# A change to a kernel

A Trainium2 kernel in Tile. Each change is traced through the code before it is run; then its result is given, and at the end why.

## The inputs

From the reference program:

~~~python
D_MODEL = 1024
BATCH = 1
SEQ = 512
DEPTH = 2
HEAD_DIM = 64
A_HEADS = 8
A_KV_HEADS = 2
A_GROUP = A_HEADS // A_KV_HEADS
A_WINDOW = 128
A_BLOCK = 128
A_BAND_BLOCKS = 3
B_HEADS = 8
GRID_W = 64
B_MAX_ROWS = 8
B_WIN_C = 16
B_QBLOCK_C = 16
B_KBAND_C = 32
FFN_HIDDEN = -(-8 * D_MODEL // (3 * 256)) * 256
ROPE_THETA = 10000.0
EPS = 1e-6
NEG = -1e30
A_Q_W = A_HEADS * HEAD_DIM
A_KV_W = A_KV_HEADS * HEAD_DIM
B_W = B_HEADS * HEAD_DIM
IN_WIDTHS = [A_Q_W, A_KV_W, A_KV_W, B_W, B_W, B_W, D_MODEL, D_MODEL]
IN_COLS = sum(IN_WIDTHS)
IN_SPLITS = np.cumsum(IN_WIDTHS)[:-1].tolist()
kernel_name = "hybrid_window_gqa_neighbourhood_encoder"
_drawn_inputs = setup_inputs
def setup_inputs(seed: int = 0) -> dict:
    key = jax.random.key(seed)
    ks = jax.random.split(key, 16)
    f32 = jnp.float32
    def w(k, shape, fan_in):
        return jax.random.normal(k, shape, f32) * (fan_in ** -0.5)
    def gain(k, shape):
        return 1.0 + 0.02 * jax.random.normal(k, shape, f32)
    return {
        "x": jax.random.normal(ks[0], (BATCH, SEQ, D_MODEL), f32),
        "positions": jnp.arange(SEQ, dtype=jnp.int32),
        "attn_norm_g": gain(ks[1], (DEPTH, D_MODEL)),
        "w_in": w(ks[2], (DEPTH, D_MODEL, IN_COLS), D_MODEL),
        "q_norm_a": gain(ks[3], (DEPTH, HEAD_DIM)),
        "k_norm_a": gain(ks[4], (DEPTH, HEAD_DIM)),
        "sink_a": 0.5 * jax.random.normal(ks[5], (DEPTH, A_HEADS), f32),
        "q_norm_b": gain(ks[6], (DEPTH, HEAD_DIM)),
        "k_norm_b": gain(ks[7], (DEPTH, HEAD_DIM)),
        "rel_bias_b": 0.1 * jax.random.normal(ks[8], (DEPTH, B_HEADS, 2 * B_MAX_ROWS - 1, 2 * B_WIN_C - 1), f32),
        "w_proj_a": w(ks[9], (DEPTH, A_Q_W, D_MODEL), A_Q_W),
        "w_proj_b": w(ks[10], (DEPTH, B_W, D_MODEL), B_W),
        "w_out": w(ks[11], (DEPTH, D_MODEL, D_MODEL), D_MODEL),
        "ffn_norm_g": gain(ks[12], (DEPTH, D_MODEL)),
        "w_gate": w(ks[13], (DEPTH, D_MODEL, FFN_HIDDEN), D_MODEL),
        "w_up": w(ks[14], (DEPTH, D_MODEL, FFN_HIDDEN), D_MODEL),
        "w_down": w(ks[15], (DEPTH, FFN_HIDDEN, D_MODEL), FFN_HIDDEN),
    }
def setup_inputs(seed=0):
    import zlib
    import numpy as np
    out = dict(_drawn_inputs(seed))
    spreads = {}
    factors = {'attn_norm_g': 8.0,
     'q_norm_a': 8.0,
     'k_norm_a': 8.0,
     'sink_a': 8.0,
     'q_norm_b': 8.0,
     'k_norm_b': 8.0,
     'rel_bias_b': 4.87,
     'ffn_norm_g': 2.762}
    for name, (base, spread) in spreads.items():
        noise = np.random.default_rng([zlib.crc32(name.encode()), seed]).standard_normal(out[name].shape)
        drawn = base * np.exp(spread * noise) if base else spread * noise
        out[name] = __import__('jax').numpy.asarray(drawn.astype(out[name].dtype))
    for name, factor in factors.items():
        out[name] = (out[name] * factor).astype(out[name].dtype)
    return out
~~~

## The kernel

This version passes the check below. Parts that the changes do not touch are left out, as marked.

~~~python
import bisect
from contextlib import ExitStack
import numpy as np
import concourse.bacc as bacc
import concourse.bass as bass
import concourse.tile as tile
from concourse import mybir
from concourse._compat import with_exitstack
from concourse.bass_utils import run_bass_kernel_spmd
F32 = mybir.dt.float32
F32R = mybir.dt.float32r
I32 = mybir.dt.int32
# ... lines 13 to 15 left out
P = 128
S = 512
D = 1024
DEPTH = 2
HD = 64
NB = S // P
# ... lines 22 to 28 stand in the diff
BACKLOG = 1.0
XLOG = 6.0
# ... lines 31 to 63 left out
    half, qcol = (i // 64)[:, None], (23 - 8 * (i // 64) - i % 8)[:, None]
# ... lines 65 to 73 left out
class Layout:
    WORDS = 1 << 22
    def __init__(self):
        self.dry = True
        self.kinds, self.starts, self.sizes, self.uses = [], [], [], []
        self.choices, self.at, self.count, self.top = [], 0, 0, 0
# ... lines 80 to 103 left out
    def pack(self):
        starts = [0] * len(self.sizes)
        self.slack = {}
        for kind in ARENAS:
            live = [i for i, k in enumerate(self.kinds) if k == kind and self.uses[i] is not None]
            u = np.array([self.uses[i] for i in live])
            size = np.array([self.sizes[i] for i in live])
            span = u[:, 1] - u[:, 0]
            orders = [
                np.lexsort((-span, -size)),
                np.argsort(-span * size, kind="stable"),
                np.argsort(-span, kind="stable"),
# ... lines 116 to 122 stand in the diff
            for i, x in zip(live, at):
# ... lines 124 to 135 stand in the diff
                free = (words if j is None else at[j]) - x
                if size[i] <= free < room:
                    best, room = x, free
# ... lines 139 to 148 stand in the diff
            rest = np.zeros(n)
            for i in np.argsort(u[:, 0], kind="stable"):
                meet = (u[:, 1] >= u[i, 0]) & (u[i, 1] >= u[:, 0])
                meet[i] = False
# ... lines 153 to 165 left out
                at[i], rest[i] = best, most
        return np.histogram(rest, (-1e9, 0, 0.5, 1, 2, 3, SLACK, 1e9))[0].tolist()
# ... lines 168 to 185 stand in the diff
    def buf(shape, dtype=F32):
        n = int(np.prod(shape))
        x = lay.place(n, dtype)
        t = arenas[dtype][:, x : x + n]
        if len(shape) == 2:
            t = t.rearrange("p (a b) -> p a b", b=shape[1])
        elif len(shape) == 3:
            t = t.rearrange("p (a b c) -> p a b c", b=shape[1], c=shape[2])
        return t
    def name_of(ap):
# ... lines 196 to 205 stand in the diff
    ready = {}
    HOPS = {("pe", "dve"): 0.2, ("pe", "act"): 0.2, ("dve", "pe"): 0.26, ("act", "pe"): 0.3, ("dve", "dve"): 0.115, ("act", "act"): 0.12}
    def at_(tensor, key):
        t, by = ready.get(tensor, (0.0, key))
        return t + HOPS.get((by, key), 0.0 if by == key else 0.15)
    def cost(eng, name, o, aps):
        n = max(x.free_size() for x in aps) / 1000.0
        in_psum = any(x.space == PS for x in aps[1:])
        if eng == "pe":
            cols = aps[2].free_size()
# ... lines 216 to 232 left out
    steps = [0]
# ... lines 234 to 239 left out
        def __init__(self, eng, key):
            self.eng, self.key = eng, key
# ... lines 242 to 270 left out
    V = Engine(nc.vector, "dve")
    A = Engine(nc.scalar, "act")
    G = Engine(nc.gpsimd, "pool")
    Q = Engine(nc.sync, "dma")
    AQ = Engine(nc.scalar, "dma")
    GQ = Engine(nc.gpsimd, "dma")
    class Slots:
        def __init__(self, n):
            self.free = [0.0] * n
# ... lines 280 to 284 left out
    class Need:
        def __init__(self, eng="dve", tiles=(), slots=(), keys=(), backlog=BACKLOG):
            self.eng, self.slots, self.keys, self.backlog = eng, slots, keys, backlog
            self.names = [name_of(t) for t in tiles] if lay.dry else []
        def met(self, slack):
            return lay.choose(lambda: self.is_met(slack))
        def is_met(self, slack):
            now = clock["pe"] + slack
            if any(k not in done for k in self.keys) or any(not x.free for x in self.slots):
                return False
            if self.eng == "any":
                return min(clock["dve"], clock["act"]) <= now + BACKLOG
            if self.eng == "pe":
                by = now - MARGIN if slack == 0.0 else now
                if any(min(x.free) > now for x in self.slots):
                    return False
            else:
                by = max(now, clock[self.eng]) + LOOK
                if clock[self.eng] > now + self.backlog:
                    return False
            return all(at_(n, self.eng) <= by for n in self.names)
    chains, done = [], set()
    def spawn(gen, after=None):
        c = [gen, Need()]
        if after is None:
            chains.append(c)
        else:
            chains.insert(chains.index(after) + 1, c)
        return c
# ... lines 314 to 337 left out
    UNIT = 3 * 0.2268
    pos = [0.0]
    due = []
    def at_pos(t, f):
        bisect.insort(due, (t, len(seq), f))
        seq.append(0)
    seq = []
    def soon(f, after=0.1):
        at_pos(pos[0] + after, f)
    def tick(dt):
        pos[0] += dt
        while due and due[0][0] <= pos[0]:
# ... lines 350 to 355 stand in the diff
        i = len(plan)
        plan.append((n, width, src))
        if on_engines:
            at_pos(total[0] - LEAD_R, lambda: w_raw(i))
            at_pos(total[0] - LEAD_P, lambda: w_parts(i))
        else:
            at_pos(total[0] - LEAD_H + later_h, lambda: w_load(i))
            at_pos(total[0] - LEAD_L + later_l, lambda: w_low(i))
        total[0] += units * UNIT
    def plan_pair(w, col, parts, row0=0, **kw):
# ... lines 366 to 369 left out
    def plan_token(w, cols):
        for k0 in range(0, KD, 2):
            at, src = 0, []
            for c, n in cols:
                src.append((at, w[P * k0 : P * k0 + 2 * P, c : c + n]))
# ... lines 375 to 380 stand in the diff
        for q in range(QUADS):
            ms = [("m", q, w, m) for w in ("w_gate", "w_up") for m in ORDER]
            ds = [("d", *groups[q], c) for c in range(KD)]
            for i, m in enumerate(ms):
                steps.append(m)
                if ds and i >= (1 if q else 5):
                    steps.append(ds.pop(0))
        return steps + [("d", *groups[-1], c) for c in range(KD)]
    quads = {}
# ... lines 390 to 417 stand in the diff
        raws[i] = buf([n1, n2])
        Q.dma_start(raws[i], ap.rearrange("(k p) n -> p k n", p=P))
    def w_parts(i):
        n1, n2, _ = plan[i]
# ... lines 422 to 426 left out
        n1, n2, ((_, ap),) = plan[i]
# ... lines 428 to 437 left out
        raw, h, lo = raws[k // 2][:, k % 2], highs[k // 2][:, k % 2], lows[k // 2][:, k % 2]
# ... lines 439 to 447 left out
    def w_low(i):
        if i not in lows:
            n1, n2, src = plan[i]
# ... lines 451 to 457 left out
    def w_take():
        i = used[0]
        used[0] += 1
        w_load(i)
        w_low(i)
        return [(highs[i][:, k], lows[i][:, k]) for k in range(plan[i][0])]
    def low_by_transfer(lo, src, h):
# ... lines 465 to 490 stand in the diff
                yield Need(keys=[(self, m)], backlog=XLOG)
                self.sums(m)
                yield Need("act", [self.source(m)])
# ... lines 494 to 497 left out
        def source(self, m):
            return {1: self.a11, 2: self.a12, 3: self.a12, 4: self.a22, 5: self.s1, 6: self.a11, 7: self.a21}[m]
        def sums(self, m):
            add = lambda o, x, y: V.tensor_tensor(o, x, y, ALU.add)
            if m == 5:
                add(self.s1, self.a21, self.a22)
            elif m == 6:
                add(self.a21, self.a11, self.a21)
                add(self.a11, self.s1, self.a11)
# ... lines 507 to 519 stand in the diff
            self.parts[m] = h, lo
    for l in range(DEPTH):
        w_in = a["w_in"][l]
        plan_token(w_in, [(QA0, 512)])
        plan_pair(w_in, KA0, KD, later_l=4.0 if l == 0 else 0.0)
# ... lines 525 to 539 left out
    def gsplit(src, hi, lo, scale=None, eng=None):
# ... lines 541 to 549 left out
        for _ in gsplit(*args, **kw):
            pass
    def mm(ps, l_, r_, start, stop):
        T.matmul(ps, l_, r_, start=start, stop=stop, skip_group_check=True)
# ... lines 554 to 563 left out
    magic = cp.tile([P, 32], I32, tag="magic", name="magic")
# ... lines 565 to 571 stand in the diff
    G.memset(vec2, 0.0)
# ... lines 573 to 603 left out
    for i, n in enumerate(("q_norm_a", "k_norm_a")):
        GQ.dma_start(gqa[:, i], a[n].rearrange("l d -> (l d)").unsqueeze(0).to_broadcast([P, DEPTH * HD]))
    snk = cp.tile([P, DEPTH, 8], F32, tag="snk", name="snk")
# ... lines 607 to 613 stand in the diff
        c = 8 * (norm // 2) + k
        return vec2T[:, 16 + c : 17 + c] if norm % 2 else vecT[:, c : c + 1]
    xT = [buf([S]) for _ in range(KD)]
    nsnk = cp.tile([P, DEPTH, 8], F32, tag="nsnk", name="nsnk")
    gb = cp.tile([P, DEPTH], F32, tag="gb", name="gb")
    def chain_tables():
        yield Need("dve", [posi], keys=["x2"])
# ... lines 621 to 627 stand in the diff
        at_slots.give(clock["dve"])
        posf = vec2T[:, 64:68]
        V.scalar_tensor_tensor(gb, vec2T[:, 0:2], HD ** -0.5, vec2T[:, 2:4], ALU.mult, ALU.mult)
# ... lines 631 to 659 left out
        yield Need(keys=["trig"])
# ... lines 661 to 683 left out
    class Norm:
        def __init__(self, i):
            self.i = i
            self.xh = [buf([S], F32R) for _ in range(KD)]
            self.xl = [buf([S], F32R) for _ in range(KD)]
            self.acc = None
        def chunk(self, k):
# ... lines 691 to 696 left out
            if k == KD - 1:
                done.add(f"acc{self.i}")
        def chain(self):
# ... lines 700 to 706 stand in the diff
            V.tensor_scalar(ms[:, :NB], ps[:, :NB], 1.0 / D, EPS, ALU.mult, ALU.add)
            at_slots.give(clock["dve"])
            self.rst = cp.tile([P, NB], F32, tag="rstd", name=nm("rstd"), bufs=2)
            rsqrt(self.rst, ms[:, :NB], NB)
# ... lines 711 to 717 stand in the diff
            V.tensor_copy(self.rows, ps)
# ... lines 719 to 725 stand in the diff
            for j in range(2):
                c = slice(P * j, P * j + P)
                for k in range(n):
                    kk = k0 + k
                    hi, lo = wk[k]
                    mm(ps[j], hi[:, c], xh[kk], kk == 0, False)
                    mm(ps[j], hi[:, c], xl[kk], False, False)
                    mm(ps[j], lo[:, c], xh[kk], False, kk == parts - 1)
                    tick(UNIT)
                    if kk == parts - 1:
# ... lines 736 to 742 stand in the diff
        for k0 in range(0, KD, 2):
            wk = w_take()
            order = [(b, k) for b in range(NB) for k in range(2)]
# ... lines 746 to 797 left out
    def rope(raw, f, tab, b, nh, res):
# ... lines 799 to 804 left out
        for half in range(2):
# ... lines 806 to 814 left out
        res.append(t1)
    TOP, BOT = slice(0, HD), slice(HD, P)
# ... lines 817 to 829 stand in the diff
                T.transpose(ps[:, 448 - P * b : 576 - P * b], t, rev)
# ... lines 831 to 838 left out
    def q_parts(tiles, col, res, scale=None):
        yield Need("pe", tiles, [at_slots])
        ps = turned(tiles, col, ident) if scale is None else turned_back(tiles, col)
        halves = []
        for own, other in HALVES:
# ... lines 844 to 852 left out
    def k_parts(tiles, col, perm, res, in_a=False):
        dst, src = (by_columns, held) if in_a else (lambda t: t, lambda t: t)
        yield Need("pe", tiles, [at_slots])
        ps = turned(tiles, col, perm)
        halves = []
        for own, other in HALVES:
# ... lines 859 to 864 left out
        for (own, other), (kh, kl) in zip(HALVES, res[-2:]):
# ... lines 866 to 873 left out
        lo, hi = span(j)
# ... lines 875 to 877 left out
    STEPS_A = (
# ... lines 879 to 885 left out
    STEPS_B = (
# ... lines 887 to 899 left out
    def keys_a(k, j):
        lo = P * span(j)[0]
        return k[:, lo : lo + width(j)]
    def head(g, q, k, v, bias, perm, init, sink, o_dst, in_a, key):
        kh, kl = k
        steps_, keys = (STEPS_A, keys_a) if in_a else (STEPS_B, keys_b)
# ... lines 906 to 908 left out
        for j in range(NB):
            yield Need("pe", [q, kh, kl], [at_slots, sb_slots])
# ... lines 911 to 917 stand in the diff
            pr.append(sb)
# ... lines 919 to 932 left out
        for j in range(NB):
# ... lines 934 to 936 left out
            else:
                V.tensor_scalar(pr[j], pr[j], rec[:, j : j + 1], None, ALU.mult)
        po = None
        for i, (turns, n, products, ends) in enumerate(steps_):
# ... lines 941 to 947 stand in the diff
                else:
                    T.transpose(pt[:, to], pr[j][:, x : x + P], perm)
# ... lines 950 to 952 left out
            th, tl = buf([n], F32R), buf([n], F32R)
            yield from gsplit(pt[:, :n], th, tl)
            at_slots.give(clock["dve"])
# ... lines 956 to 962 stand in the diff
            th_slots.give(clock["pe"])
        done.add(f"{key}products{g}")
        yield Need("act", [po])
# ... lines 966 to 974 left out
        src = a["rel_bias_b"]
        base = (l * 8 + h) * 15 * BW + 8
        for half in range(2):
# ... lines 978 to 994 left out
    def mask_a(j):
        lo, hi = span(j)
        return maskA[:, P * (lo - j + 1) : P * (hi - j + 2)]
# ... lines 998 to 1004 stand in the diff
            turn_over(3)
        first_parts(k)
        A.activation(held(nrm.xh[k]), by_columns(ps), AF.Copy, scale=gain(0, k))
# ... lines 1008 to 1013 left out
        nrm.acc = sq
        if k == KD - 1:
            done.add("acc0")
    def layer(l):
        nrm = norms[2 * l]
# ... lines 1019 to 1029 left out
        key = f"l{l}"
# ... lines 1031 to 1038 left out
        def chain_kv():
            yield Need(keys=[f"kv{l}", f"tabs{l}", f"rst{nrm.i}"])
            kt, vt = kv
            kv.clear()
            res = []
# ... lines 1044 to 1050 stand in the diff
                r = act()
                A.copy(r, ps)
# ... lines 1053 to 1233 left out
        nrm = norms[2 * l + 1] = Norm(2 * l + 1)
        for n in range(KD):
            yield f"{key}m{n + 1}"
        for dp in range(4):
# ... lines 1238 to 1248 left out
            yield from pair_matmul(KD, mh, ml, evac_x)
        last = l == DEPTH - 1
        A.activation(warm, ones, AF.Silu)
# ... lines 1252 to 1265 stand in the diff
                    A.copy(xo[b][:, S * half : S * half + S], ps)
                    at_slots.give(clock["act"])
            done.add("xo")
        xs = {}
        def chain_x():
# ... lines 1271 to 1279 left out
            def high(m, src):
                yield Need("act", [src])
                h = buf([4, 256], F32R)
                A.copy(h, src)
                xs[m] = src, h
            def low(m):
                src, h = xs[m]
                yield Need("dve", [h], backlog=XLOG)
                lo = buf([4, 256], F32R)
                V.tensor_tensor(lo, src, h.bitcast(F32), ALU.subtract)
                xs[m] = h, lo
                done.add(f"x{l}{m}")
# ... lines 1292 to 1338 left out
        def quadrant(q, w, i, t, src, sign):
            if w == "w_gate":
# ... lines 1341 to 1368 stand in the diff
                of, c = o[:, 256 * f : 256 * f + 256], slice(P * f, P * f + P)
                for k in range(4):
                    mm(of, hi[:, k, c], xh[:, k], m in (1, 5) and f == k == 0, False)
                    mm(of, hi[:, k, c], xl[:, k], False, False)
                    mm(of, lo[:, k, c], xh[:, k], False, k == 3)
# ... lines 1374 to 1380 stand in the diff
                A.copy(ps["s"], o)
            def plus(to):
# ... lines 1383 to 1389 stand in the diff
                6: seed_c,
                2: lambda: quadrant(q, w, 0, 0, o, 1.0),
                7: lambda: quadrant(q, w, 1, 1, plus(act()), -1.0),
# ... lines 1393 to 1395 left out
        def d_products(o, c, fs, wk, first, last_):
            at = slice(P * (c % 2), P * (c % 2) + P)
            for n, (f, (hi, lo)) in enumerate(zip(fs, wk)):
                h, lw = u[f]
# ... lines 1400 to 1406 left out
        def evac_d(k, o):
            add_x(k, o)
# ... lines 1409 to 1441 stand in the diff
                _, q, w, m = step
                yield f"x{l}{m}"
                if quads[l, q, w].first:
                    yield (quads[l, q, w], m, "parts")
                yield from m_step(q, w, m)
            else:
                _, f0, n, c = step
                if f0 == 0:
                    yield f"{key}u0"
# ... lines 1451 to 1469 stand in the diff
                    yield from d_products(os_[j], c + j, fs, wk[2 * half : 2 * half + 2], half == 0, half == 1)
                    if half:
                        evac_d(c + j, os_[j])
# ... lines 1473 to 1493 left out
    lay = Layout()
# ... lines 1495 to 1501 left out
~~~

## The check

Each version is built for the chip and then run in the instruction-level simulator with its race detector on. The run must end, and the outputs must be finite and agree with the reference within bounds. A version can fail by a data race, a semaphore race, a deadlock, NaN or inf, wrong values, a read of memory that it has not written, or a refusal by the build. The simulator fills memory that was never written with NaN and refuses most reads of bytes that still belong to an earlier tile. Tile gives a tile its slot at its first write; tiles of one tag take their slots in the order in which the code first writes them, while other ready work may be reordered; a deadlock over slots is found when the kernel is built.

## Change 1, to the kernel above

~~~diff
--- before.py
+++ after.py
@@ -22,7 +22,8 @@
 KD = D // P
 FFN = 2816
 QUADS = (FFN - 256) // 512
-ARENAS = {F32: 20480, F32R: 32128}
+PS = bass.MemoryType.PSUM
+ARENAS = {F32: 21248, F32R: 31360, PS: 8 * 512}
 SLACK = 4.0
 SB_TILES = 6
 ZB_AHEAD = 4
@@ -116,7 +117,11 @@
                 np.lexsort((-span * size, -size > -1000)),
                 np.lexsort((u[:, 0], -size)),
             ]
-            fits = [f for o in orders if (f := self.packed(u, size, o, ARENAS[kind])) is not None]
+            fits = []
+            for margin in (2.0, 1.0, 0.5, 0.0, None):
+                fits = [f for o in orders if (f := self.fitted(u, size, o, ARENAS[kind], margin)) is not None]
+                if fits:
+                    break
             if not fits:
                 raise RuntimeError(f"no room in the arena for {kind}")
             self.slack[kind], _, at = min((self.spread(u, size, f, ARENAS[kind]), i, f) for i, f in enumerate(fits))
@@ -124,12 +129,23 @@
                 starts[i] = int(x)
         self.starts = starts
         self.dry, self.count = False, 0
-    def packed(self, u, size, order, words):
+    def fitted(self, u, size, order, words, margin):
+        order = list(order)
+        meet = (u[None, :, 1] >= u[:, None, 0]) & (u[:, None, 1] >= u[None, :, 0])
+        if margin is not None:
+            meet |= (u[None, :, 3] + margin > u[:, None, 2]) & (u[:, None, 3] + margin > u[None, :, 2])
+        for _ in range(30):
+            at, failed = self.packed(meet, size, order, words)
+            if failed is None:
+                return at
+            order.remove(failed)
+            order.insert(0, failed)
+        return None
+    def packed(self, meet, size, order, words):
         at = np.zeros(len(size), np.int64)
         placed = np.zeros(len(size), bool)
         for i in order:
-            idx = np.nonzero(placed)[0]
-            c = idx[(u[idx, 1] >= u[i, 0]) & (u[i, 1] >= u[idx, 0])]
+            c = np.nonzero(placed & meet[i])[0]
             c = c[np.argsort(at[c], kind="stable")]
             x, best, room = 0, None, 1 << 30
             for j in (*c, None):
@@ -139,10 +155,10 @@
                 if j is not None:
                     x = max(x, at[j] + size[j])
             if best is None:
-                return None
+                return None, i
             at[i] = best
             placed[i] = True
-        return at
+        return at, None
     def spread(self, u, size, at, words):
         n = len(size)
         for _ in range(3):
@@ -168,18 +184,16 @@
 @with_exitstack
 def trunk(ctx: ExitStack, tc: tile.TileContext, a: dict, out: bass.AP, lay: Layout):
     nc = tc.nc
-    PS = bass.MemoryType.PSUM
     cp = ctx.enter_context(tc.tile_pool(name="cp", bufs=1))
     ar = ctx.enter_context(tc.tile_pool(name="ar", bufs=1))
     sp = ctx.enter_context(tc.tile_pool(name="sp", bufs=2))
-    pm = ctx.enter_context(tc.tile_pool(name="pm", bufs=4, space=PS))
-    pa = ctx.enter_context(tc.tile_pool(name="pa", bufs=4, space=PS))
+    pb = ctx.enter_context(tc.tile_pool(name="pb", bufs=1, space=PS))
     uid = [0]
     def nm(s):
         uid[0] += 1
         return f"{s}_{uid[0]}"
     arenas = {
-        k: ar.tile([P, lay.WORDS if lay.dry else n], k, tag=f"ar{k}", name=f"arena{i}")
+        k: (pb if k == PS else ar).tile([P, lay.WORDS if lay.dry else n], F32 if k == PS else k, tag=f"ar{i}", name=f"arena{i}")
         for i, (k, n) in enumerate(ARENAS.items())
     }
     arena_names = {t.tensor.name for t in arenas.values()}
@@ -196,10 +210,8 @@
         return lay.owner(ap.offset) if ap.tensor.name in arena_names else ap.tensor.name
     def act(dtype=F32):
         return buf([S], dtype)
-    def mm_bank():
-        return pm.tile([P, S], F32, tag="mm", name=nm("mm"))
-    def at_bank():
-        return pa.tile([P, S], F32, tag="at", name=nm("at"))
+    def bank():
+        return buf([S], PS)
     def small(w, dtype=F32):
         return sp.tile([P, w], dtype, tag=f"s{w}_{dtype}", name=nm("sm"), bufs=6)
     clock = {"pe": 0.0, "dve": 0.0, "act": 0.0, "pool": 0.0, "dma": 0.0}
@@ -350,6 +362,7 @@
             due.pop(0)[2]()
     plan = []
     LEAD_H, LEAD_L, LEAD_RAW, LEAD_PREP = 23.0, 15.0, 14.0, 6.5
+    LEAD_MOVE, LEAD_LAST, LEAD_SUMS, LEAD_V = 5.0, 14.0, 6.0, 12.0
     LEAD_R, LEAD_P = 23.0, 9.0
     total = [0.0]
     def slab(n, width, src, units, later_h=0.0, later_l=0.0, on_engines=False):
@@ -375,6 +388,18 @@
                 at += n
             slab(2, 512, src, 8)
     ORDER = (1, 5, 6, 2, 7, 3, 4)
+    DORDER = (1, 5, 6, 3, 7, 4, 2)
+    def token_steps():
+        steps = []
+        for q in range(QUADS):
+            ms = [("m", q, w, m) for w in ("w_gate", "w_up") for m in ORDER]
+            ds = [("D", q - 1, m) for m in DORDER] if q else [("t", *x) for x in np.ndindex(2, NB)]
+            for i, m in enumerate(ms):
+                steps.append(m)
+                for _ in range(i % 2 if q else 2 * (i >= 5)):
+                    if ds:
+                        steps.append(ds.pop(0))
+        return steps + [("D", QUADS - 1, m) for m in DORDER]
     def ffn_steps():
         groups = [(0, 2)] + [(2 + 4 * i, 4) for i in range(QUADS)]
         steps = []
@@ -390,28 +415,39 @@
     def plan_ffn(l):
         plan_pair(a["w_gate"][l], 0, KD, on_engines=True)
         plan_pair(a["w_up"][l], 0, KD)
-        steps = ffn_steps()
-        for step in steps if l < DEPTH - 1 else steps[:-KD]:
+        down = a["w_down"][l]
+        for step in ffn_steps() if l < DEPTH - 1 else token_steps():
             if step[0] == "m":
                 _, q, w, m = step
                 if m == ORDER[0]:
                     t = total[0]
                     early = 18.0 if q == 0 and w == "w_gate" else 0.0
-                    quads[l, q, w] = Quad(a[w][l], 256 + 512 * q, t - early, early > 0.0)
+                    col = 256 + 512 * q
+                    srcs = [a[w][l][512 * h : 512 * h + 512, col : col + 512] for h in range(2)]
+                    quads[l, q, w] = Quad(srcs, t - early, early > 0.0, l == DEPTH - 1)
                 quads[l, q, w].due(m, total[0] - early)
                 early = max(0.0, early - 1.2)
                 total[0] += 24 * 0.12
+            elif step[0] == "D":
+                _, q, m = step
+                if m == DORDER[0]:
+                    f0 = 256 + 512 * q
+                    srcs = [down[f0 + 256 * h : f0 + 256 * h + 256] for h in range(2)]
+                    early = LEAD_LAST if q == QUADS - 1 else 0.0
+                    quads[l, q, "w_down"] = Quad(srcs, total[0] - early, False, True)
+                quads[l, q, "w_down"].due(m, total[0] - early)
+                at_pos(total[0] - LEAD_V, lambda key=("go", q, m): done.add(key))
+                total[0] += 4 * UNIT
+            elif step[0] == "t":
+                _, half, b = step
+                if b == 0:
+                    slab(2, S, [(0, down[:256, S * half : S * half + S])], 0, -7.0, 2.0)
+                total[0] += 2 * UNIT
             else:
                 _, f0, n, c = step
                 if c % 2 == 0:
                     slab(n, 256, [(0, a["w_down"][l][P * f0 : P * (f0 + n), P * c : P * c + 256])], 0, 3.0 if f0 else -7.0, 2.0)
                 total[0] += n * UNIT
-        if l == DEPTH - 1:
-            f0 = steps[-1][1]
-            for half, pair in np.ndindex(2, 2):
-                rows = a["w_down"][l][P * (f0 + 2 * pair) : P * (f0 + 2 * pair + 2)]
-                slab(2, S, [(0, rows[:, S * half : S * half + S])], 0, 3.0, 2.0)
-                total[0] += 2 * NB * UNIT
     highs, lows, raws, used = {}, {}, {}, [0]
     def w_raw(i):
         n1, n2, ((_, ap),) = plan[i]
@@ -465,26 +501,39 @@
         A.activation(lo, h.bitcast(F32), AF.Copy, scale=-1.0)
         GQ.dma_start(lo, src, accum_op=ALU.add)
     class Quad:
-        def __init__(self, w, col, t, first):
-            self.w, self.col, self.first = w, col, first
+        def __init__(self, srcs, t, first, transfers):
+            self.srcs = [x.rearrange("(k p) n -> p k n", p=P) for x in srcs]
+            self.first = first
+            self.halves = not transfers
+            self.moved = (1, 2, 4) if transfers and not first else ()
+            self.shape = [self.srcs[0].shape[1], self.srcs[0].shape[2] // 2]
             self.parts = {}
-            at_pos(t - LEAD_PREP - LEAD_RAW, self.load)
+            at_pos(t - LEAD_PREP - LEAD_RAW - (LEAD_MOVE if self.moved else 0.0), self.load)
         def load(self):
-            self.raw = []
-            for h in range(2):
-                t = buf([4, 512])
-                src = self.w[512 * h : 512 * h + 512, self.col : self.col + 512]
-                Q.dma_start(t, src.rearrange("(k p) n -> p k n", p=P))
-                self.raw.append(t)
-            (self.a11, self.a21), (self.a12, self.a22) = ((t[:, :, :256], t[:, :, 256:]) for t in self.raw)
-            self.s1 = buf([4, 256])
+            k, n = self.shape
+            if self.halves:
+                wide = [buf([k, 2 * n]) for _ in range(2)]
+                for t, src in zip(wide, self.srcs):
+                    Q.dma_start(t, src)
+                (self.a11, self.a21), (self.a12, self.a22) = ((t[:, :, :n], t[:, :, n:]) for t in wide)
+            else:
+                blocks = {}
+                for x, y in ((0, 0), (1, 0), (1, 1), (0, 1)):
+                    blocks[x, y] = buf(self.shape)
+                    Q.dma_start(blocks[x, y], self.srcs[y][:, :, n * x : n * x + n])
+                self.a11, self.a21, self.a12, self.a22 = (blocks[z] for z in ((0, 0), (1, 0), (0, 1), (1, 1)))
+            self.s1 = buf(self.shape)
             if self.first:
                 spawn(self.chain())
         def due(self, m, t):
             if self.first:
                 at_pos(t - LEAD_PREP, lambda: done.add((self, m)))
                 return
-            at_pos(t - LEAD_PREP, lambda: (self.sums(m), self.high(m)))
+            if m in self.moved:
+                at_pos(t - LEAD_PREP - LEAD_MOVE, lambda: (self.high(m), self.low(m)))
+                return
+            at_pos(t - LEAD_PREP - (LEAD_SUMS if self.moved else 0.0), lambda: self.sums(m))
+            at_pos(t - LEAD_PREP, lambda: self.high(m))
             at_pos(t - LEAD_PREP + 1.8, lambda: self.low(m))
         def chain(self):
             for m in ORDER:
@@ -507,13 +556,16 @@
             elif m == 3:
                 add(self.a12, self.a12, self.a11)
         def high(self, m):
-            src, h = self.source(m), buf([4, 256], F32R)
+            src, h = self.source(m), buf(self.shape, F32R)
             A.copy(h, src)
             self.parts[m] = src, h
         def low(self, m):
             src, h = self.parts[m]
-            lo = buf([4, 256], F32R)
-            if self.first and m not in (1, 2):
+            lo = buf(self.shape, F32R)
+            if m in self.moved:
+                n = self.shape[1]
+                low_by_transfer(lo, self.srcs[m != 1][:, :, n * (m == 4) : n * (m == 4) + n], h)
+            elif self.first and m not in (1, 2):
                 low_by_transfer(lo, src, h)
             else:
                 V.tensor_tensor(lo, src, h.bitcast(F32), ALU.subtract)
@@ -565,7 +617,7 @@
     trig = cp.tile([P, 2, NB, 32], F32, tag="trig", name="trig")
     idle = trig[:, 0].rearrange("p b f -> p (b f)")
     def turn_over(n):
-        ps = mm_bank()
+        ps = bank()
         for _ in range(n):
             T.matmul(ps[:, :P], idle, idle, start=True, stop=True)
     G.memset(idle, 0.0)
@@ -607,7 +659,7 @@
     GQ.dma_start(snk, a["sink_a"].rearrange("l h -> (l h)").unsqueeze(0).to_broadcast([P, DEPTH * 8]))
     GQ.dma_start(cst[:, P:], a["consts"][:, P:])
     turn_over(7)
-    ps = at_bank()
+    ps = bank()
     T.transpose(ps[:, :16], vec, ident[:16, :16])
     V.tensor_copy(vecT, ps[:, :16])
     def gain(norm, k):
@@ -621,7 +673,7 @@
         V.tensor_copy(vec2[64:68], posi[64:68])
         yield Need("pe", [vec2], [at_slots])
         at_slots.take()
-        ps = at_bank()
+        ps = bank()
         T.transpose(ps[:, :P], vec2, ident)
         yield Need("dve", [ps])
         V.tensor_copy(vec2T, ps[:, :P])
@@ -700,7 +752,7 @@
             yield Need(keys=[f"acc{self.i}"])
             yield Need("pe", [self.acc], [at_slots])
             at_slots.take()
-            ps = at_bank()
+            ps = bank()
             for b in range(NB):
                 T.matmul(ps[:, b : b + 1], self.acc[:, P * b : P * b + P], ones[:, 0:1], start=True, stop=True)
             ms = small(32)
@@ -711,7 +763,7 @@
             done.add(f"rst{self.i}")
             yield Need("pe", [self.rst], [at_slots])
             at_slots.take()
-            ps = at_bank()
+            ps = bank()
             for b in range(NB):
                 T.transpose(ps[:, P * b : P * b + P], self.rst[:, b : b + 1].to_broadcast([P, P]), ident)
             self.rows = buf([S])
@@ -719,7 +771,7 @@
             at_slots.give(clock["dve"])
             done.add(f"rows{self.i}")
     def pair_matmul(parts, xh, xl, evac):
-        ps = [mm_bank(), mm_bank()]
+        ps = [bank(), bank()]
         for k0 in range(0, parts, 4):
             n = min(4, parts - k0)
             wk = w_take()
@@ -736,7 +788,7 @@
                         evac(j, ps[j])
                     yield UNIT
     def token_matmul(nrm, evac, begin=None):
-        ps = [mm_bank() for _ in range(NB)]
+        ps = [bank() for _ in range(NB)]
         if begin is not None:
             begin(0)
             tick(0.0)
@@ -817,13 +869,13 @@
     HALVES = ((TOP, BOT), (BOT, TOP))
     def turned(tiles, col, perm):
         at_slots.take()
-        ps = at_bank()
+        ps = bank()
         for b in range(NB):
             T.transpose(ps[:, P * b : P * b + P], tiles[b][:, col : col + P], perm)
         return ps
     def turned_back(tiles, col):
         at_slots.take()
-        ps = at_bank()
+        ps = bank()
         for b in range(NB):
             t = tiles[b][:, col : col + P]
             if b:
@@ -911,7 +963,7 @@
             n = width(j) if in_a else 2 * P
             at_slots.take()
             sb_slots.take()
-            ps = at_bank()
+            ps = bank()
             mm(ps[:, :n], q[:, P * j : P * j + P], keys(kh, j), True, False)
             mm(ps[:, :n], q[:, P * j : P * j + P], keys(kl, j), False, True)
             sb = buf([n])
@@ -941,7 +993,7 @@
             yield Need("pe", [pr[t[0]] for t in turns], [at_slots, th_slots])
             at_slots.take()
             th_slots.take()
-            pt = at_bank()
+            pt = bank()
             for j, x, to in turns:
                 if isinstance(to, int):
                     T.transpose(pt[:, to : to + 256].rearrange("p (a n) -> p a n", n=64)[:, 0::3, :], pr[j][:, x : x + P], rev2)
@@ -956,7 +1008,7 @@
             yield Need("pe", [th, tl, v], [at_slots] if po is None else [])
             if po is None:
                 at_slots.take()
-                po = at_bank()
+                po = bank()
             for c, cols, to in products:
                 mm(po[:, to], v[:, c, :], th[:, cols], i == 0 and c == 0, False)
                 mm(po[:, to], v[:, c, :], tl[:, cols], False, i == len(steps_) - 1 and c == products[-1][0])
@@ -998,7 +1050,7 @@
     norms = {}
     def start(nrm, k):
         done.add(f"x{k}")
-        ps = at_bank()
+        ps = bank()
         for b in range(NB):
             T.transpose(ps[:, P * b : P * b + P], xin[k][:, b, :], ident)
         if not k:
@@ -1044,7 +1096,7 @@
             for t in (kt, vt):
                 yield Need("pe", [t], [at_slots])
                 at_slots.take()
-                ps = at_bank()
+                ps = bank()
                 for b in range(NB):
                     T.transpose(ps[:, P * b : P * b + P], t[:, P * b : P * b + P], ident)
                 yield Need("act", [ps])
@@ -1252,14 +1304,14 @@
         spawn(nrm.chain())
         xo = []
         def chain_out():
-            yield Need(keys=["x_out"])
+            yield Need(keys=["x_out", f"rows{nrm.i}"])
             for b in range(NB):
                 xo.append(buf([D]))
                 for half in range(2):
                     part = xT[4 * half : 4 * half + 4]
                     yield Need("pe", part, [at_slots])
                     at_slots.take()
-                    ps = at_bank()
+                    ps = bank()
                     for i in range(4):
                         T.transpose(ps[:, P * i : P * i + P], part[i][:, P * b : P * b + P], ident)
                     yield Need("act", [ps])
@@ -1341,28 +1393,87 @@
                 g = gs[i, t] = act()
                 A.activation(g, src, AF.Silu, scale=sign)
                 return
-            hs, ls = us[q][i]
             g = gs[i, t]
             if sign > 0:
                 V.tensor_tensor(g, src, g, ALU.mult)
             else:
                 V.scalar_tensor_tensor(g, src, sign, g, ALU.mult, ALU.mult)
+            if last:
+                blocks[q, i, t] = g.rearrange("p (j n) -> p j n", j=2)
+                done.add(("u", q, i, t))
+                return
+            hs, ls = us[q][i]
             at = slice(256 * t, 256 * t + 256)
             g3 = g.rearrange("p (j n) -> p j n", j=2)
             A.copy(hs[:, :, at], g3)
             soon(lambda: V.tensor_tensor(ls[:, :, at], g3, hs[:, :, at].bitcast(F32), ALU.subtract), 1.0)
+        blocks = {}
+        vs = {}
+        def chain_v(q):
+            def high(m, src):
+                yield Need("act", [src])
+                h = buf([2, 256], F32R)
+                A.copy(h, src)
+                vs[q, m] = src, h
+            def low(m):
+                src, h = vs[q, m]
+                yield Need("dve", [h], backlog=XLOG)
+                lo = buf([2, 256], F32R)
+                V.tensor_tensor(lo, src, h.bitcast(F32), ALU.subtract)
+                vs[q, m] = h, lo
+                done.add(("v", q, m))
+            def go(m, i, t):
+                yield Need(keys=[("u", q, i, t), ("go", q, m)])
+                return blocks[q, i, t]
+            b11 = yield from go(1, 0, 0)
+            yield from high(1, b11)
+            yield from low(1)
+            if q == QUADS - 1:
+                b22 = yield from go(3, 1, 1)
+                yield from high(3, b22)
+                yield from low(3)
+            b12 = yield from go(5, 0, 1)
+            yield Need("dve", [b12], backlog=XLOG)
+            n1, n2 = buf([2, 256]), buf([2, 256])
+            V.tensor_tensor(n1, b11, b12, ALU.subtract)
+            yield from high(5, n1)
+            yield from low(5)
+            b22 = yield from go(6, 1, 1)
+            yield Need("dve", [b22], backlog=XLOG)
+            V.scalar_tensor_tensor(n2, n1, -1.0, b22, ALU.mult, ALU.subtract)
+            yield from high(6, n2)
+            yield from low(6)
+            if q < QUADS - 1:
+                b22 = yield from go(3, 1, 1)
+                yield from high(3, b22)
+                yield from low(3)
+            yield from go(7, 1, 1)
+            yield Need(backlog=XLOG)
+            V.tensor_tensor(b12, b22, b12, ALU.subtract)
+            yield from high(7, b12)
+            yield from low(7)
+            b21 = yield from go(4, 1, 0)
+            yield Need("dve", [b21], backlog=XLOG)
+            V.scalar_tensor_tensor(n1, n2, -1.0, b21, ALU.mult, ALU.subtract)
+            yield from high(4, n1)
+            yield from low(4)
+            yield from go(2, 1, 0)
+            yield from high(2, b21)
+            yield from low(2)
         ps = {}
         us = {}
         def m_step(q, w, m):
             if m == 1:
                 ps.clear()
-                if w == "w_up":
+                if w == "w_up" and last:
+                    spawn(chain_v(q))
+                elif w == "w_up":
                     us[q] = [(buf([2, S], F32R), buf([2, S], F32R)) for _ in range(2)]
                     u.extend((hs[:, j], ls[:, j]) for hs, ls in us[q] for j in range(2))
-            bank = {1: "a", 2: "a", 5: "d", 6: "b", 7: "b", 4: "b", 3: "c"}[m]
+            at = {1: "a", 2: "a", 5: "d", 6: "b", 7: "b", 4: "b", 3: "c"}[m]
             if m in (1, 5):
-                ps[bank] = at_bank()
-            o = ps[bank]
+                ps[at] = bank()
+            o = ps[at]
             hi, lo = quads[l, q, w].parts[m]
             xh, xl = xs[m]
             for f in range(2):
@@ -1374,7 +1485,7 @@
                     tick(3 * 0.12)
                     yield UNIT
             def seed():
-                ps["b"] = mm_bank()
+                ps["b"] = bank()
                 A.copy(ps["b"], o)
             def fetch():
                 ps["s"] = act()
@@ -1383,7 +1494,7 @@
                 V.tensor_tensor(to, o, ps["s"], ALU.add)
                 return to
             def seed_c():
-                ps["c"] = plus(mm_bank())
+                ps["c"] = plus(bank())
             soon({
                 1: seed,
                 5: fetch,
@@ -1409,33 +1520,77 @@
             if k % 2:
                 norms[2 * l + 2].chunk(k - 1)
                 norms[2 * l + 2].chunk(k)
-        def finish(f0):
-            yield "xo"
-            rows = out.rearrange("o (b p) d -> (o b) p d", p=P)
-            for half in range(2):
-                ps = [[(mm_bank(), slice(0, S))] for _ in range(NB)]
-                if half:
-                    ps[-1] = [(ps[-1][0][0], slice(0, S // 2)), (at_bank(), slice(S // 2, S))]
-                for pair in range(2):
-                    wk = w_take()
-                    for b in range(NB):
-                        t = slice(P * b, P * b + P)
-                        for bank, cols in ps[b]:
-                            n = cols.stop - cols.start
-                            for k, (hi, lo) in enumerate(wk):
-                                h, lw = u[f0 + 2 * pair + k]
-                                mm(bank[:, :n], h[:, t], hi[:, cols], pair == k == 0, False)
-                                mm(bank[:, :n], h[:, t], lo[:, cols], False, False)
-                                mm(bank[:, :n], lw[:, t], hi[:, cols], False, pair == k == 1)
-                                tick(UNIT * n / S)
-                                yield UNIT
-                            if pair:
-                                own = slice(S * half + cols.start, S * half + cols.stop)
-                                o = xo[b][:, own]
-                                V.tensor_tensor(o, o, bank[:, :n], ALU.add)
-                                (AQ if cols.start else Q).dma_start(rows[b][:, own], o)
+        rows = out.rearrange("o (b p) d -> (o b) p d", p=P)
+        pd = {}
+        def t_step(half, b, wk):
+            o = bank()
+            t = slice(P * b, P * b + P)
+            for k, (hi, lo) in enumerate(wk):
+                h, lw = u[k]
+                mm(o, h[:, t], hi, k == 0, False)
+                mm(o, h[:, t], lo, False, False)
+                mm(o, lw[:, t], hi, False, k == 1)
+                tick(UNIT)
+                yield UNIT
+            x = xo[b][:, S * half : S * half + S]
+            soon(lambda: V.tensor_tensor(x, x, o, ALU.add))
+        DBLOCK = {1: (0, 0), 2: (0, 0), 6: (0, 1), 3: (0, 1), 5: (1, 1), 7: (1, 1), 4: (1, 0)}
+        def d_step(q, m):
+            at = "D" if m in (1, 6, 7, 4) else "E"
+            if m in (1, 5, 2):
+                pd[at] = [bank() for t in range(2)]
+            hi, lo = quads[l, q, "w_down"].parts[m]
+            h, lw = vs[q, m]
+            half, th = DBLOCK[m]
+            final = q == QUADS - 1 and m in (3, 7, 4, 2)
+            for t in range(2):
+                pieces = [(pd[at][t], slice(0, S))]
+                if final and m == DORDER[-1] and t:
+                    pieces = [(pd[at][t], slice(0, S // 2)), (bank(), slice(S // 2, S))]
+                for o, cols in pieces:
+                    n = cols.stop - cols.start
+                    for k in range(2):
+                        ht, lt = h[:, k, P * t : P * t + P], lw[:, k, P * t : P * t + P]
+                        mm(o[:, :n], ht, hi[:, k, cols], m in (1, 5, 2) and k == 0, False)
+                        mm(o[:, :n], ht, lo[:, k, cols], False, False)
+                        mm(o[:, :n], lt, hi[:, k, cols], False, k == 1)
+                        tick(UNIT * n / S)
+                        yield UNIT
+                    def add(o=o, t=t, n=n, at=S * half + cols.start):
+                        b = 2 * th + t
+                        x = xo[b][:, at : at + n]
+                        V.tensor_tensor(x, x, o[:, :n], ALU.add if half == 0 else ALU.subtract)
+                        if final:
+                            (AQ if n < S and at % S == 0 else Q).dma_start(rows[b][:, at : at + n], x)
+                    if final and m == DORDER[-1]:
+                        add()
+                    else:
+                        soon(add)
         if last:
             spawn(chain_out())
+            for i, step in enumerate(token_steps()):
+                if step[0] == "m":
+                    _, q, w, m = step
+                    if i == 2:
+                        done.add("x_out")
+                    yield f"x{l}{m}"
+                    if quads[l, q, w].first:
+                        yield (quads[l, q, w], m, "parts")
+                    yield from m_step(q, w, m)
+                elif step[0] == "t":
+                    _, half, b = step
+                    if half == b == 0:
+                        yield f"{key}u0"
+                        yield f"{key}u1"
+                        yield "xo"
+                    if b == 0:
+                        wk = w_take()
+                    yield from t_step(half, b, wk)
+                else:
+                    _, q, m = step
+                    yield ("v", q, m)
+                    yield from d_step(q, m)
+            return
         steps_ = ffn_steps()
         for i, step in enumerate(steps_[:-KD]):
             if step[0] == "m":
@@ -1451,19 +1606,14 @@
                     yield f"{key}u1"
                 if c % 2 == 0:
                     wk = w_take()
-                o = mm_bank()
+                o = bank()
                 yield from d_products(o, c, range(f0, f0 + n), wk, True, True)
                 soon(lambda c=c, o=o: add_x(c, o))
-                if last and c == KD - 1 and f0 + n == steps_[-1][1]:
-                    soon(lambda: done.add("x_out"))
         _, f0, n, _ = steps_[-1]
-        if last:
-            yield from finish(f0)
-            return
         norms[2 * l + 2] = Norm(2 * l + 2)
         for c in range(0, KD, 2):
             wk = w_take()
-            os_ = [mm_bank(), mm_bank()]
+            os_ = [bank(), bank()]
             for half in range(2):
                 for j in range(2):
                     fs = range(f0 + 2 * half, f0 + 2 * half + 2)
~~~

### Trace

1. The diff, hunk by hunk.
 - `ARENAS`: F32 20480 to 21248, F32R 32128 to 31360, and a new PSUM kind of 4096 words.
 - `pack`/`fitted`/`packed`: overlap matrix `meet`, five margins, 30 reorders.
 - Pools `pm` and `pa` become `pb`; `mm_bank` and `at_bank` become `bank()`, which is `buf([S], PS)`.
 - New leads, `DORDER`, `token_steps`; `plan_ffn` plans "D" and "t" steps for the last layer.
 - `Quad`: row sources, block loads, `moved = (1, 2, 4)`, a general `shape`.
 - `chain_out` also waits for `rows{nrm.i}`.
 - `quadrant`, `chain_v`, `m_step`: last-layer activations stay in `blocks`, with operands in `vs`.
 - `finish` is replaced by `t_step` and `d_step`.

2. SBUF sum: 20480 + 32128 = 52608 words and 21248 + 31360 = 52608 words. The total is unchanged.

3. PSUM placement: can a buffer straddle banks? Every PSUM buffer has 512 words, so `x = max(x, at[j] + size[j])` gives only multiples of 512. The tile is 4096 × 4 = 16 KiB, exactly the partition in the Trainium skill's PSUM page. Each buffer is one bank.

4. Can more than eight banks be live? In the last FFN, "D" and "E" hold two each from step 5 to step 3. An m group holds "a", "b" and "d", and from `seed_c` on "c" in place of "d": at most three. The sum is seven. "E" is renewed at step 2, after its last read for step 3. All sizes are equal and one order sorts by start, so with margin `None` it colours intervals without waste. The recording of `uses`, its columns 2 and 3, and `place` are left out. No fault appears in the printed part.

5. Plan against execution: for q=0, `2 * (i >= 5)` drains eight "t" steps at i=5..8. For q≥1, `i % 2` emits seven "D" steps out of 14. The last seven follow. An m step ticks 8 × 0.36 = 2.88 = 24 × 0.12, a D step four `UNIT`, a t step two. Positions agree. `w_take` at `b == 0` matches one `slab` per half.

6. Algebra of the D steps. With A = [[-a11,-a12],[a21,a22]] and B = -v, the Winograd operands are v11, v21, v22, v11-v12, -n1-v22, v22-v12 and -n2-v21. These are what `chain_v` builds for 1, 2, 3, 5, 6, 7 and 4. Block (0,0) gets P1 and P2; (0,1) gets U2 and P5+P3; (1,1) gets P5 and U3; (1,0) gets U3 plus P4. Half 1 is subtracted, which agrees with B = -v. The algebra holds only if step 2 multiplies the original a12 and step 3 the summed a12.

7. Partial reads of "D": does the add after step 7 miss the value before step 4 accumulates? The add for t=0 runs at the next tick, inside t=1. The add for t=1 runs at the first tick of the next step; where that is step 4, as in the last quad, it comes after matmuls into the other bank `pd["D"][0]` only. The code's order is right, and Tile orders same-bank accesses of one tensor.

8. Starts: `m in (1, 5, 2) and k == 0` starts each new bank. 6, 7, 4 and 3 add. The split piece at the end uses its own `bank()` with its own start. The flags close.

9. The output: step 3 finishes (0,1) after step 6, 7 finishes (1,1) after 5, 4 finishes (1,0), 2 finishes (0,0). The deferred add of step 4 for t=1 runs on the first tick of step 2, and the last adds run at once. `xo` is awaited before the first t step. Nothing is lost.

10. Block loading: `blocks[x, y]` takes `srcs[y]` at columns n·x, so a12 is (0,1): second row half, first columns. `self.srcs[m != 1][:, :, n * (m == 4) : ...]` names the same DRAM bytes for 1, 2 and 4. Down shapes are [2, 512], and both `hi[:, k, cols]` and `ht` are 128-partition operands. Legal.

11. In-place sums: is each source read before it is overwritten? Step 1: `high(1)` runs at t1-11.5, `sums(6)` at t6-12.5, and t6 is at least 5.4 later. It closes. For gate and up, `ORDER` puts 2 two steps before 3: `high(2)` at t2-11.5 and `sums(3)` at t2+5.76-12.5 = t2-6.7. It closes.

12. For w_down, `DORDER = (1, 5, 6, 3, 7, 4, 2)` puts 3 before 2. `sums(3)` runs at t3-12.5. Three D steps separate the two, at least 12 × 0.68 = 8.2, so `high(2)` runs at t2-11.5 ≥ t3-3.3. By then `add(self.a12, self.a12, self.a11)` has run in place, with a11 already holding s1+a11. `source(2)` is still `self.a12`, so h is the rounded sum a12+a11+a21+a22. The early shift of the last quad moves both equally. This happens in all five down quads.

13. Does the transfer repair it? `low_by_transfer(lo, ..., h)` writes -h and adds the DRAM a12, so lo = a12-h. Then h+lo returns a12 apart from rounding, and the result is not grossly wrong. But lo is now about -(a11+a21+a22), 1.7 times a weight, instead of a rounding remainder. It is stored in F32R, and the DMA page says that a float32r destination casts.

14. What that costs: step 2 computes ht·hi + ht·lo + lt·hi and omits lt·lo. That omission is harmless only when lo is tiny. Here lt·lo is of first order in the activation's rounding, and lo's own rounding is of the same order. Both large parts must cancel, so P2 keeps about single-pass F32R accuracy, in block (0,0), over 1280 of 2816 hidden rows. The Trainium skill does not give F32R's width, and the bounds are not printed. The three-product split throughout the kernel, even in the last down projection where no later layer amplifies an error, points to bounds that a single pass would miss.

15. Weighing. Banks, schedules, starts, algebra and space close as far as the lines go. Accesses stay in tiles that Tile orders, so no race or hang was found. The one fault, certain on every schedule, is that a12 is overwritten before `high(2)`; it costs precision in a quarter of the output and leaves finite values. Whether that passes the bounds is the open point. The forecast leans to wrong values.

Verdict before the run: it gives wrong values (chance of passing: 42 in 100).

### Result

The version passed the check. It also gave the right result on a Trainium2 chip.

## Why change 1 passed

A near version deadlocked:

~~~text
DeadlockException: Deadlock detected!
Tile at_69_944 (needed by I-945, InstMatmult from kernel.py::265) is waiting for a slot of tag 'b4' of pool 'pb' (bufs=1); all of that tag's slots are held by at_65_908.
If the tiles on a line above must be live at the same time, raise bufs= for their tag or give some of them another tag.
  line 1654, in kernel: with tile.TileContext(nc) as tc:
~~~

From that version to this one (the hunks that bear on the fault; 24 others are left out):

~~~diff
--- before.py
+++ after.py
@@ -23,5 +23,6 @@
 FFN = 2816
 QUADS = (FFN - 256) // 512
-ARENAS = {F32: 21248, F32R: 31360}
+PS = bass.MemoryType.PSUM
+ARENAS = {F32: 21248, F32R: 31360, PS: 8 * 512}
 SLACK = 4.0
 SB_TILES = 6
@@ -194,5 +194,5 @@
         return f"{s}_{uid[0]}"
     arenas = {
-        k: ar.tile([P, lay.WORDS if lay.dry else n], k, tag=f"ar{k}", name=f"arena{i}")
+        k: (pb if k == PS else ar).tile([P, lay.WORDS if lay.dry else n], F32 if k == PS else k, tag=f"ar{i}", name=f"arena{i}")
         for i, (k, n) in enumerate(ARENAS.items())
     }
@@ -211,13 +211,6 @@
     def act(dtype=F32):
         return buf([S], dtype)
-    rings = [0, 0]
-    def bank(i):
-        return pb.tile([P, S], F32, tag=f"b{i}", name=nm("at" if i >= 4 else "mm"))
-    def mm_bank():
-        rings[0] += 1
-        return bank((rings[0] - 1) % 4)
-    def at_bank():
-        rings[1] += 1
-        return bank(4 + (rings[1] - 1) % 4)
+    def bank():
+        return buf([S], PS)
     def small(w, dtype=F32):
         return sp.tile([P, w], dtype, tag=f"s{w}_{dtype}", name=nm("sm"), bufs=6)
~~~

The place most easily broken is bank reuse. In the near version `at_bank` rotated blindly: `return bank(4 + (rings[1] - 1) % 4)`, each bank its own tag with one slot. The message has `at_69_944` waiting for `b4`, held by `at_65_908`. Numbers 65 to 69 fit one full turn of that ring. Likely `at_slots` counted a free bank among the three between, but the ring forced `b4`, whose last use came later in the code. The message does not name the chains.

This version has `return buf([S], PS)`: a slice of one PSUM arena tile, which is allocated once, so no per-bank slot can be waited for. `pack` places each bank from lifetimes recorded by the dry build; `c = np.nonzero(placed & meet[i])[0]` keeps any two whose uses overlap apart. With equal 512-word sizes, start order and margin `None` need no more banks than are live together, and each slice is exactly one 2 KiB bank. Tile still orders two engines' accesses to one bank of the shared tile; two TensorE accesses get queue order only.

The rule comes from the message and the check's text: a tag's slot is freed only after its holder's last use, and tiles of a tag are first written in code order. The deadlock gave no program, so nothing of it reached a chip. This version was right on a Trainium2 chip.

The trace in hindsight. Steps 14 and 15 went wrong. Steps 12 and 13 hold: `add(self.a12, self.a12, self.a11)` runs before `high(2)` for `w_down`, and the transfer makes h + lo equal a12 again. So the passing version has this loss of precision, and its result is still within the bounds. Step 14 took "The three-product split throughout the kernel" as a sign of tight bounds; it gave the extent of the loss but did not size it against the output. The printed code limits it: the dropped product, `lw` times lo, is large in P2 only, 256 rows in each of five quads, added once to `xo` in the last layer with nothing after it. The bounds themselves are not printed, so the printed code could not settle whether the loss fails the check.

Step 4 reached the bank packing rightly but counted only m, D and E banks; t steps, `chain_out` and the `at_slots` users were not counted. No step asked how `bank()` differs from a slot ring, where the near version broke.

To carry over. When PSUM banks move from a pool tag to planned placement, check that reuse follows last use rather than a fixed rotation. When an operand's high part comes from changed data but h + lo still gives the right value, size the dropped low-by-low product before forecasting wrong values.
